# A change to a kernel

A Trainium2 kernel in Tile. Each change is traced through the code before it is run; then its result is given, and at the end why.

## The inputs

From the reference program:

~~~python
D_MODEL = 1024
BATCH = 1
SEQ = 2048
DEPTH = 1
CHUNK = 64
Q_BLOCK = 128
MEM_LEN = 256
FOX_HEAD_DIM = 64
FOX_WIDTH = 3 * D_MODEL // 8
FOX_HEADS = FOX_WIDTH // FOX_HEAD_DIM
MLSTM_HEADS = 4
MLSTM_WIDTH = 3 * D_MODEL // 8
MLSTM_HEAD_DIM = MLSTM_WIDTH // MLSTM_HEADS
MEM_HEADS = 4
MEM_WIDTH = D_MODEL // 4
MEM_HEAD_DIM = MEM_WIDTH // MEM_HEADS
MIX_WIDTH = FOX_WIDTH + MLSTM_WIDTH + MEM_WIDTH
CONV_WIDTH = 4
LN_EPS = 1e-5
DEEPNORM_ALPHA = (2.0 * DEPTH) ** 0.25
DEEPNORM_BETA = (8.0 * DEPTH) ** -0.25
IN_SPLITS = (FOX_WIDTH, FOX_WIDTH, FOX_WIDTH, FOX_HEADS, FOX_WIDTH,
             MLSTM_WIDTH, MLSTM_WIDTH, MLSTM_WIDTH, MLSTM_HEADS, MLSTM_HEADS, MLSTM_WIDTH, MLSTM_WIDTH,
             MEM_WIDTH, MEM_WIDTH)
IN_COLS = sum(IN_SPLITS)
kernel_name = "fox_mlstm_memory_hybrid_deepnorm"
_first_inputs = setup_inputs
~~~

The reference program's inputs, by name, type and shape:

~~~text
x: float32 [1, 2048, 1024]
mem: float32 [1, 256, 1024]
w_in: float32 [1, 1024, 3982]
fox_f_bias: float32 [1, 6]
mlstm_conv_w: float32 [1, 4, 768]
mlstm_conv_b: float32 [1, 768]
mlstm_i_bias: float32 [1, 4]
mlstm_f_bias: float32 [1, 4]
mlstm_norm_g: float32 [1, 384]
w_mem_kv: float32 [1, 1024, 512]
w_out: float32 [1, 1024, 1024]
ln_g: float32 [1, 1024]
ln_b: float32 [1, 1024]
~~~

## The kernel

This version passes the check below.

~~~python
import math
from contextlib import ExitStack
import numpy as np
import concourse.bass as bass
import concourse.tile as tile
from concourse import mybir
from concourse.masks import make_identity
from concourse._compat import with_exitstack
F32 = mybir.dt.float32
F32R = mybir.dt.float32r
BF16 = mybir.dt.bfloat16
AF = mybir.ActivationFunctionType
ALU = mybir.AluOpType
AX = mybir.AxisListType
PSUM = bass.MemoryType.PSUM
DRAM = bass.MemoryType.DRAM
P = 128
D = 1024
T = 2048
KT = D // P
BLK = 512
NBLK = T // BLK
FH, FD = 6, 64
LH, LD = 4, 96
LW = LH * LD
MH = 4
NMEM = 256
EPS = 1e-5
ALPHA = 2.0 ** 0.25
NEG = -1e30
KAPPA_INV = 4.0 * math.sqrt(LD)
O_FQ, O_FK, O_FV, O_FF, O_FZ = 0, 384, 768, 1152, 1158
O_MQ, O_MK, O_MV, O_MI, O_MF, O_MO, O_MZ = 1542, 1926, 2310, 2694, 2698, 2702, 3086
O_RQ, O_RZ = 3470, 3726
def _cols():
    r = lambda a, n: list(range(a, a + n))
    groups = [r(O_FF, 6) + r(O_MF, 4) + r(O_MI, 4) + r(O_RZ, 256)]
    groups += [r(O_RQ, 128), r(O_RQ + 128, 128)]
    groups += [r(O_MQ + 128 * j, 128) for j in range(3)]
    groups += [r(O_MK + 128 * j, 128) for j in range(3)]
    rows = r(O_MV, LW) + r(O_MO, LW) + r(O_MZ, LW)
    groups += [rows[288 * j:288 * (j + 1)] for j in range(4)]
    for p in range(FH // 2):
        for h in (2 * p, 2 * p + 1):
            groups.append(r(O_FQ + 64 * h, 64) + r(O_FK + 64 * h, 64))
        groups.append(r(O_FV + 128 * p, 128) + r(O_FZ + 128 * p, 128))
    return groups
GROUPS = _cols()
G_GATE, G_RQ, G_LQK, G_LROW, G_FOX = 0, 1, 3, 9, 13
MGROUPS = [list(range(0, 128)), list(range(128, 256)), list(range(256, 512))]
def _offsets(groups):
    off, o = [], 0
    for g in groups:
        off.append(o)
        o += KT * len(g)
    return off, o
W_OFF, W_TOT = _offsets(GROUPS)
M_OFF, M_TOT = _offsets(MGROUPS)
@with_exitstack
def kernel_body(ctx: ExitStack, tc: tile.TileContext, xt, x, wg, memt, wm, wo, cw, gb, ng, lg, lb, out):
    nc = tc.nc
    PE, ACT, DVE, POOL, SP = nc.tensor, nc.scalar, nc.vector, nc.gpsimd, nc.sync
    def pool(name, bufs, space=None):
        kw = {"space": space} if space is not None else {}
        return ctx.enter_context(tc.tile_pool(name=name, bufs=bufs, **kw))
    cp = pool("const", 1)
    sp = pool("sb", 2)
    pp = pool("ps", 1, PSUM)
    dp = pool("dram", 1, DRAM)
    BUFS = dict(x=16, raw=3, w=5, kb=5, qb=3, v=8, p=2, ph=2, pl=3, acc=2, ot=1, zs=4, tz=2, y=2,
                ta=6, cst=2, st=2, mx=2, pj=2, o=1, ms=1, sm=3, gs=6)
    n = [0]
    def sb(shape, dt, tag, name=None):
        n[0] += 1
        return sp.tile(shape, dt, tag=tag, name=f"{name or tag}_{n[0]}", bufs=BUFS[tag])
    def ps(tag):
        n[0] += 1
        return pp.tile([P, 512], F32, tag=tag, name=f"{tag}_{n[0]}", bufs=BUFS[tag])
    def const(shape, dt, name):
        return cp.tile(shape, dt, tag=name, name=name)
    def dram(shape, dt, name):
        return dp.tile(shape, dt, tag=name, name=name)
    mm = PE.matmul
    def dma(out, in_):
        fix = lambda a: a.bitcast(F32) if a.dtype == F32R else a
        SP.dma_start(out=fix(out), in_=fix(in_))
    ident = const([P, P], F32, "ident")
    make_identity(nc, ident)
    ident_r = const([P, P], F32R, "ident_r")
    DVE.tensor_copy(ident_r, ident)
    ident_b = const([P, P], BF16, "ident_b")
    DVE.tensor_copy(ident_b, ident)
    stack2 = const([P, 64], F32, "stack2")
    DVE.tensor_tensor(stack2, ident[:, 0:64], ident[:, 64:128], op=ALU.add)
    twos = const([P, 1], F32, "twos")
    POOL.memset(twos, 2.0)
    mrow_b = const([P, P], BF16, "mrow_b")
    POOL.memset(mrow_b, 0.0)
    POOL.affine_select(mrow_b, mrow_b, pattern=[[-1, P]], compare_op=ALU.is_ge, fill=NEG, base=0,
                       channel_multiplier=1)
    mcol_b = const([P, 2, P], BF16, "mcol_b")
    POOL.memset(mcol_b[:, 0, :], NEG)
    POOL.memset(mcol_b[:, 1, :], 0.0)
    POOL.affine_select(mcol_b[:, 1, :], mcol_b[:, 1, :], pattern=[[1, P]], compare_op=ALU.is_ge, fill=NEG,
                       base=0, channel_multiplier=-1)
    ones_c = const([FH, 1], F32, "ones_c")
    POOL.memset(ones_c, 1.0)
    mhalf = const([P, LH], F32, "mhalf")
    POOL.memset(mhalf, -0.5)
    gb_sb = const([P, 14], F32, "gb_sb")
    dma(out=gb_sb, in_=gb.partition_broadcast(P))
    ng_sb = const([P, LW], F32, "ng_sb")
    cw_sb = const([P, 6, 5], F32, "cw_sb")
    zero_r = const([2, NMEM], F32R, "zero_r")
    POOL.memset(zero_r.bitcast(F32), 0.0)
    tail = const([P, 6, 3], F32, "tail")
    POOL.memset(tail, 0.0)
    cc = const([FH, 1], F32, "ccarry")
    POOL.memset(cc, 0.0)
    mcar = const([LH, 1], F32, "mcarry")
    POOL.memset(mcar, 0.0)
    NKM, NQM = 5, 3
    KMB = [const([P, BLK], F32R, f"km{i}") for i in range(NKM)]
    QMB = [const([P, BLK], F32R, f"qm{i}") for i in range(NQM)]
    for t_ in KMB + QMB:
        POOL.memset(t_.bitcast(F32)[64:68, :], 1.0)
    rot = {"k": 0, "q": 0}
    def km_next():
        rot["k"] += 1
        return KMB[(rot["k"] - 1) % NKM]
    def qm_next():
        rot["q"] += 1
        return QMB[(rot["q"] - 1) % NQM]
    qk_scr = [dram([2 * LW, BLK], F32, f"qk_scr{b}") for b in range(NBLK)]
    row_scr = [dram([P, LH * 97 + 2 * LW], F32, f"row_scr{t}") for t in range(T // P)]
    c_scr = [dram([FH, 2, BLK], F32, f"c_scr{b}") for b in range(NBLK)]
    m_scr = [dram([LH, BLK], F32, f"m_scr{b}") for b in range(NBLK)]
    d_scr = [dram([LH, 4], F32, f"d_scr{b}") for b in range(NBLK)]
    y_scr = [dram([BLK, D], F32, f"y_scr{b}") for b in range(NBLK)]
    km_scr = {}
    kb_scr = {}
    v_scr = {}
    def split(raw, dst_hi, dst_lo):
        ACT.copy(dst_hi, raw)
        DVE.tensor_tensor(dst_lo, raw, dst_hi.bitcast(F32), op=ALU.subtract)
    def load_w(src, off, ncol):
        hi, lo = [], []
        nk = 8 if ncol == 128 else 4
        for k0 in range(0, KT, nk):
            raw = sb([P, 1152], F32, "raw")
            dma(out=raw[:, 0:nk * ncol], in_=src[:, off + k0 * ncol:off + (k0 + nk) * ncol])
            h = sb([P, 1152], F32R, "w", "wh")
            l = sb([P, 1152], F32R, "w", "wl")
            split(raw[:, 0:nk * ncol], h[:, 0:nk * ncol], l[:, 0:nk * ncol])
            hi.append(h)
            lo.append(l)
        def acc(part, k):
            t_ = (hi if part == 0 else lo)[k // nk]
            return t_[:, (k % nk) * ncol:(k % nk + 1) * ncol]
        return acc
    xs = {}
    def load_x(b):
        hi, lo = [], []
        for k0 in range(0, KT, 2):
            raw = sb([P, 1152], F32, "raw")
            dma(out=raw[:, 0:1024], in_=xt[b, :, k0 * BLK:(k0 + 2) * BLK])
            h = sb([P, 1024], F32R, "x", "xh")
            l = sb([P, 1024], F32R, "x", "xl")
            split(raw[:, 0:1024], h, l)
            hi.append(h)
            lo.append(l)
        xs[b] = lambda part, k: (hi if part == 0 else lo)[k // 2][:, (k % 2) * BLK:(k % 2 + 1) * BLK]
    PASSES = ((0, 0), (0, 1), (1, 0))
    def proj_cols(w, xa, nfree=BLK):
        t_ = ps("pj")
        for k in range(KT):
            for i, (a, b) in enumerate(PASSES):
                mm(t_[:, 0:nfree], w(a, k), xa(b, k), start=(k == 0 and i == 0), stop=(k == KT - 1 and i == 2))
        return t_
    def proj_rows(w, xa, c0, dst):
        for k in range(KT):
            for i, (a, b) in enumerate(PASSES):
                mm(dst, xa(a, k)[:, c0:c0 + P], w(b, k), start=(k == 0 and i == 0), stop=(k == KT - 1 and i == 2))
    def make_q(src):
        qm, qb = qm_next(), sb([P, BLK], F32R, "qb")
        ACT.activation(qm[0:64, :], src, AF.Copy, scale=0.125)
        DVE.scalar_tensor_tensor(qb[64:128, :], src, 0.125, qm[0:64, :].bitcast(F32), op0=ALU.mult,
                                 op1=ALU.subtract)
        dma(out=qb[0:64, :], in_=qm[0:64, :])
        return qm, qb
    def make_k(src, nk, lo_part):
        km, kb = km_next(), sb([P, BLK], F32R, "kb")
        ACT.copy(kb[64:128, 0:nk], src)
        if lo_part:
            ACT.copy(km[0:64, 0:nk], src)
            DVE.tensor_tensor(kb[0:64, 0:nk], src, km[0:64, 0:nk].bitcast(F32), op=ALU.subtract)
        else:
            DVE.tensor_tensor(kb[0:64, 0:nk], src, kb[64:128, 0:nk].bitcast(F32), op=ALU.subtract)
            dma(out=km[0:64, 0:nk], in_=kb[64:128, 0:nk])
        return km, kb
    def att_max(it):
        qm, ks, diag = it["qm"], it["ks"], it["diag"]
        npc = len(ks)
        m4 = sb([P, 4], F32, "sm", "m4")
        if not diag:
            km = ks[0][0]
            for s2 in range(2):
                t_ = ps("mx")
                for s in range(2):
                    mm(t_[:, s * 256:(s + 1) * 256], qm[0:64, (2 * s2 + s) * P:(2 * s2 + s + 1) * P],
                       km[0:64, 0:NMEM], start=True, stop=True)
                DVE.tensor_reduce(m4[:, 2 * s2:2 * s2 + 2], t_.rearrange("p (s k) -> p s k", s=2), axis=AX.X,
                                  op=ALU.max)
        else:
            mp = sb([P, 4, NBLK], F32, "sm", "mp")
            for s in range(4):
                for i, (km, kb, nk) in enumerate(ks):
                    dg = i == npc - 1
                    t_ = ps("mx")
                    ncol = (s + 1) * P if dg else BLK
                    w_ = max(256, ncol)
                    mm(t_[:, 0:w_], qm[0:66, s * P:(s + 1) * P], km[0:66, 0:w_], start=True, stop=not dg)
                    if dg:
                        mm(t_[:, s * P:(s + 1) * P], ident_b, mrow_b, start=False, stop=True)
                    DVE.reduce_max(mp[:, s, i:i + 1], t_[:, 0:ncol], axis=AX.X)
            if npc > 1:
                DVE.reduce_max(m4, mp[:, :, 0:npc], axis=AX.X)
            else:
                m4 = mp[:, :, 0]
        r8 = sb([P, 2, 4], F32R, "sm", "r8")
        DVE.tensor_scalar(r8[:, 0, :], m4, -1.0, None, op0=ALU.mult)
        DVE.scalar_tensor_tensor(r8[:, 1, :], m4, -1.0, r8[:, 0, :].bitcast(F32), op0=ALU.mult, op1=ALU.subtract)
        t_ = ps("ms")
        PE.transpose(t_.bitcast(F32R)[0:8, 0:P], r8.rearrange("p a b -> p (a b)"), ident_r)
        rr = sb([8, P], F32R, "sm", "rr")
        DVE.tensor_copy(rr, t_[0:8, 0:P])
        for i in range(2):
            dma(out=qm[66 + i:67 + i, :], in_=rr[4 * i:4 * i + 4, :])
    def att_sum(it):
        qm, qb, ks, diag, vget = it["qm"], it["qb"], it["ks"], it["diag"], it["v"]
        o = ps("o")
        chunks = []
        for i in reversed(range(len(ks))):
            km, kb, nk = ks[i]
            dg = diag and i == len(ks) - 1
            for j in range(nk // P):
                chunks.append((km, kb, j, i, min(j * P, 256) if dg else 0, dg))
        hold = diag and len(ks) == 1
        acc = None
        for ci, (km, kb, j, i, q0, dg) in enumerate(chunks):
            nq = BLK - q0
            last = ci == len(chunks) - 1
            st = ps("st")
            kc = slice(j * P, (j + 1) * P)
            mm(st[:, 0:nq], km[0:68, kc], qm[0:68, q0:BLK], start=True, stop=False)
            if dg and j < 3:
                mm(st[:, 0:P], ident_b, mcol_b[:, 1, :], start=False, stop=False)
            elif dg:
                mm(st[:, 0:256], ident_b, mcol_b.rearrange("p a b -> p (a b)"), start=False, stop=False)
            mm(st[:, 0:nq], kb[:, kc], qb[:, q0:BLK], start=False, stop=True)
            p_ = sb([P, BLK], F32, "acc" if ci == 0 else "p")
            ph = sb([P, BLK], F32R, "ph")
            pl = sb([P, BLK], F32R, "pl")
            ACT.activation(p_[:, 0:nq], st[:, 0:nq], AF.Exp)
            ACT.copy(ph[:, 0:nq], p_[:, 0:nq])
            DVE.tensor_tensor(pl[:, 0:nq], p_[:, 0:nq], ph[:, 0:nq].bitcast(F32), op=ALU.subtract)
            v_ = vget(i, j)
            mm(o[:, q0:BLK], v_, ph[:, 0:nq], start=(ci == 0), stop=False)
            if hold and ci == 0:
                held = (v_, pl)
            else:
                mm(o[:, q0:BLK], v_, pl[:, 0:nq], start=False, stop=last and not hold)
            if ci == 0:
                acc = p_
            else:
                POOL.tensor_tensor(acc[:, q0:BLK], acc[:, q0:BLK], p_[:, 0:nq], op=ALU.add)
        if hold:
            mm(o, held[0], held[1], start=False, stop=True)
        ot = sb([P, BLK], F32, "ot")
        ACT.copy(ot, o)
        t_ = ps("ms")
        for s in range(4):
            mm(t_[:, s * 64:(s + 1) * 64], ot[:, s * P:(s + 1) * P], stack2, start=True, stop=True)
        for s in range(4):
            mm(t_[:, 256 + s:257 + s], acc[:, s * P:(s + 1) * P], twos, start=True, stop=True)
        rec = sb([P, 4], F32, "sm", "rec")
        DVE.reciprocal(rec, t_[:, 256:260])
        yt = it["y"]
        DVE.tensor_tensor(yt, t_[:, 0:256].rearrange("p (s d) -> p s d", s=4),
                          rec.unsqueeze(2).broadcast_to([P, 4, 64]), op=ALU.mult)
        DVE.tensor_tensor(yt, yt, it["zs"], op=ALU.mult)
    def put_y(b, col, ytile, w_):
        dma(out=y_scr[b][:, col:col + w_].rearrange("(s p) c -> p s c", p=P), in_=ytile)
    def gates(hf, g14):
        f10 = g14[:, :, 0:10]
        def small(name):
            return sb([P, 8, 10], F32, "gs", name)
        nx, ax, e, z2, h_ = (small(s) for s in ("nx", "ax", "e", "z2", "hh"))
        z = ax
        DVE.tensor_scalar(nx, f10, 0.0, None, op0=ALU.min)
        DVE.scalar_tensor_tensor(ax, f10, -1.0, f10, op0=ALU.mult, op1=ALU.max)
        ACT.activation(e, ax, AF.Exp, scale=-1.0)
        DVE.tensor_scalar(z, e, 2.0, None, op0=ALU.add)
        DVE.reciprocal(z2, z)
        DVE.tensor_tensor(z, e, z2, op=ALU.mult)
        DVE.tensor_tensor(z2, z, z, op=ALU.mult)
        DVE.tensor_scalar(h_, z2, 1.0 / 17.0, None, op0=ALU.mult)
        for d_ in (15, 13, 11, 9, 7, 5, 3):
            DVE.scalar_tensor_tensor(h_, h_, 1.0 / d_, z2, op0=ALU.add, op1=ALU.mult)
        DVE.scalar_tensor_tensor(h_, h_, 1.0, z, op0=ALU.add, op1=ALU.mult)
        res = []
        lsps = []
        for bi in range(2):
            lsp = sb([P, 4, 68], F32, "tz", "lsp")
            bs = slice(4 * bi, 4 * bi + 4)
            POOL.memset(lsp, 0.0)
            DVE.scalar_tensor_tensor(lsp[:, :, 0:6], h_[:, bs, 0:6], -2.0, nx[:, bs, 0:6], op0=ALU.mult, op1=ALU.add)
            DVE.scalar_tensor_tensor(lsp[:, :, 32:36], h_[:, bs, 6:10], -2.0, nx[:, bs, 6:10], op0=ALU.mult,
                                     op1=ALU.add)
            DVE.tensor_copy(lsp[:, :, 64:68], g14[:, bs, 10:14])
            lsps.append(lsp)
        for bi in range(2):
            b = 2 * hf + bi
            lsp = lsps[bi]
            t_ = ps("ms")
            for s in range(4):
                PE.transpose(t_[0:68, s * P:(s + 1) * P], lsp[:, s, :], ident)
            crow = sb([FH, BLK], F32, "ta", "crow")
            DVE.tensor_tensor_scan(crow, ones_c.broadcast_to([FH, BLK]), t_[0:6, :], cc, op0=ALU.mult, op1=ALU.add)
            DVE.tensor_copy(cc, crow[:, BLK - 1:BLK])
            nch = sb([FH, BLK], F32R, "ta", "nch")
            ncl = sb([FH, BLK], F32R, "ta", "ncl")
            DVE.tensor_scalar(nch, crow, -1.0, None, op0=ALU.mult)
            DVE.scalar_tensor_tensor(ncl, crow, -1.0, nch.bitcast(F32), op0=ALU.mult, op1=ALU.subtract)
            dma(out=c_scr[b][:, 0, :], in_=nch)
            dma(out=c_scr[b][:, 1, :], in_=ncl)
            v3 = lambda a: a.rearrange("p (c t) -> p c t", t=P)
            ends = lambda a: v3(a)[:, :, P - 1:P]
            bc = lambda a: a.broadcast_to([LH, 4, P])
            qrow = sb([P, BLK], F32, "ta", "qrow")
            POOL.memset(qrow, 0.0)
            lf = sb([LH, BLK], F32, "ta", "lf")
            ACT.copy(lf, t_[32:36, :])
            br = sb([LH, BLK], F32, "ta", "br")
            for s in range(4):
                cs = slice(s * P, (s + 1) * P)
                DVE.tensor_tensor_scan(br[:, cs], ones_c[0:LH].broadcast_to([LH, P]), lf[:, cs], 0.0, op0=ALU.mult,
                                       op1=ALU.add)
            ii = lf
            ACT.copy(ii, t_[64:68, :])
            ar = qrow[0:4, :]
            DVE.tensor_tensor(ar, ii, br, op=ALU.subtract)
            ml = lf
            for s in range(4):
                cs = slice(s * P, (s + 1) * P)
                DVE.tensor_tensor_scan(ml[:, cs], ar[:, cs], ar[:, cs], -3e38, op0=ALU.max, op1=ALU.max)
            mc = sb([LH, 5, 1], F32, "sm", "mc")
            DVE.tensor_copy(mc[:, 0, :], mcar)
            DVE.tensor_tensor_scan(mc[:, 1:5, 0], ends(ml)[:, :, 0], ends(br)[:, :, 0], mc[:, 0, :], op0=ALU.max,
                                   op1=ALU.add)
            DVE.tensor_copy(mcar, mc[:, 4, :])
            mt = ml
            DVE.tensor_tensor(v3(mt), v3(ml), bc(mc[:, 0:4, :]), op=ALU.max)
            DVE.tensor_tensor(v3(qrow[32:36, :]), bc(mc[:, 0:4, :]), v3(mt), op=ALU.subtract)
            DVE.scalar_tensor_tensor(qrow[64:68, :], br, -1.0, mt, op0=ALU.mult, op1=ALU.subtract)
            DVE.tensor_tensor(v3(qrow[96:100, :]), v3(ar), bc(ends(mt)), op=ALU.subtract)
            nm = br
            DVE.tensor_scalar(nm, mt, -1.0, None, op0=ALU.mult)
            dma(out=m_scr[b][:, :], in_=nm)
            de = sb([LH, 4], F32, "sm", "de")
            DVE.tensor_tensor(de, mc[:, 0:4, 0], ends(mt)[:, :, 0], op=ALU.subtract)
            ACT.activation(de, de, AF.Exp)
            dma(out=d_scr[b][:, :], in_=de)
            t2 = ps("ms")
            for s in range(4):
                PE.transpose(t2[:, s * P:(s + 1) * P], qrow[:, s * P:(s + 1) * P], ident)
            t2v = t2.rearrange("p (s q c) -> p s q c", s=4, q=4)
            acol = cp.tile([P, 4, 4], F32, tag=f"acol{b % 2}", name=f"acol{b}")
            exq = cp.tile([P, 4, 3, 4], F32, tag=f"exq{b % 2}", name=f"exq{b}")
            DVE.tensor_copy(acol, t2v[:, :, 0, 0:4])
            ACT.activation(exq, t2v[:, :, 1:4, 0:4], AF.Exp)
            dec = cp.tile([P, LH, 4], F32, tag=f"dec{b % 2}", name=f"dec{b}")
            dma(out=dec.rearrange("p h c -> p (h c)"),
                         in_=d_scr[b].rearrange("h c -> (h c)").unsqueeze(0).broadcast_to([P, LH * 4]))
            res.append((acol, exq, dec))
        return res
    cstate = [None]
    c0 = sb([LD, LH, 97], F32, "cst")
    POOL.memset(c0, 0.0)
    cstate[0] = c0
    def ml_cols(j, b, w):
        t_ = proj_cols(w, xs[b])
        u = sb([P, 516], F32, "ta", "u")
        DVE.tensor_copy(u[:, 0:3], tail[:, j, :])
        ACT.copy(u[:, 3:515], t_)
        DVE.tensor_copy(tail[:, j, :], u[:, 512:515])
        v_ = sb([P, 516], F32, "ta", "cv")
        ACT.activation(v_[:, 0:512], t_, AF.Identity, scale=cw_sb[:, j, 3:4], bias=cw_sb[:, j, 4:5])
        for i in range(3):
            DVE.scalar_tensor_tensor(v_[:, 0:512], u[:, i:i + 512], cw_sb[:, j, i:i + 1], v_[:, 0:512], op0=ALU.mult,
                                     op1=ALU.add)
        ACT.activation(u[:, 0:512], v_[:, 0:512], AF.Tanh, scale=0.5)
        DVE.scalar_tensor_tensor(v_[:, 0:512], u[:, 0:512], 1.0, v_[:, 0:512], op0=ALU.add, op1=ALU.mult)
        dma(out=qk_scr[b][j * P:(j + 1) * P, :], in_=v_[:, 0:512])
    def ml_rows(g, tt, w):
        b, s = tt // 4, tt % 4
        t_ = ps("pj")
        proj_rows(w, xs[b], s * P, t_[:, 0:288])
        lo_, hi_ = 288 * g, 288 * (g + 1)
        stg = sb([P, 292], F32, "tz", "stg")
        a, e = max(lo_, 0), min(hi_, LW)
        if a < e:
            nh = (e - a) // LD
            h0 = a // LD
            vv = stg[:, 0:nh * 97].rearrange("p (h e) -> p h e", e=97)
            POOL.memset(vv[:, :, 96:97], 1.0)
            ACT.copy(vv[:, :, 0:96], t_[:, 0:nh * LD].rearrange("p (h e) -> p h e", e=LD))
            dma(out=row_scr[tt][:, h0 * 97:(h0 + nh) * 97], in_=stg[:, 0:nh * 97])
        a, e = max(lo_, LW), min(hi_, 2 * LW)
        if a < e:
            c = slice(a - lo_, e - lo_)
            o_ = sb([P, 292], F32, "tz", "stg")
            ACT.activation(o_[:, 0:e - a], t_[:, c], AF.Tanh, scale=0.5)
            DVE.tensor_scalar(o_[:, 0:e - a], o_[:, 0:e - a], 0.5, 0.5, op0=ALU.mult, op1=ALU.add)
            dma(out=row_scr[tt][:, 388 + a - LW:388 + e - LW], in_=o_[:, 0:e - a])
        a, e = max(lo_, 2 * LW), min(hi_, 3 * LW)
        if a < e:
            c = slice(a - lo_, e - lo_)
            o_ = sb([P, 292], F32, "tz", "stg")
            ACT.activation(o_[:, 0:e - a], t_[:, c], AF.Tanh, scale=0.5)
            DVE.scalar_tensor_tensor(o_[:, 0:e - a], o_[:, 0:e - a], 1.0, t_[:, c], op0=ALU.add, op1=ALU.mult)
            dma(out=row_scr[tt][:, 772 + a - 2 * LW:772 + e - 2 * LW], in_=o_[:, 0:e - a])
    def ml_chunk(tt, cols):
        b, s = tt // 4, tt % 4
        acol, exq, dec = cols
        qk = sb([LD, 8, P], F32, "raw", "qk")
        dma(out=qk, in_=qk_scr[b][:, s * P:(s + 1) * P].rearrange("(m d) t -> d m t", d=LD))
        rw = sb([P, 1156], F32, "raw", "rows")
        dma(out=rw, in_=row_scr[tt][:, :])
        dd = sb([P, LH, P], F32, "ta", "dd")
        dma(out=dd, in_=m_scr[b][:, s * P:(s + 1) * P].unsqueeze(0).broadcast_to([P, LH, P]))
        vv = rw[:, 0:388].rearrange("p (h e) -> p h e", e=97)
        so = rw[:, 388:772].rearrange("p (h e) -> p h e", e=LD)
        gz = rw[:, 772:1156]
        for h in range(LH):
            ACT.activation(dd[:, h, :], dd[:, h, :], AF.Exp, bias=acol[:, s, h:h + 1])
        POOL.affine_select(dd, dd, pattern=[[0, LH], [1, P]], compare_op=ALU.is_ge, fill=0.0, base=0,
                           channel_multiplier=-1)
        st = ps("st")
        for h in range(LH):
            mm(st[:, h * P:(h + 1) * P], qk[:, 4 + h, :], qk[:, h, :], start=True, stop=True)
        DVE.tensor_tensor(dd, st.rearrange("p (h t) -> p h t", h=LH), dd, op=ALU.mult)
        kt = ps("ms")
        for h in range(LH):
            PE.transpose(kt[:, h * LD:(h + 1) * LD], qk[:, 4 + h, :], ident[0:LD, 0:LD])
        kr = sb([P, LH, LD], F32, "ta", "kr")
        ACT.copy(kr.rearrange("p h d -> p (h d)"), kt[:, 0:LW])
        vw = sb([P, LH, 97], F32, "ta", "vw")
        POOL.tensor_tensor(vw, vv, exq[:, s, 2, :].unsqueeze(2).broadcast_to([P, LH, 97]), op=ALU.mult)
        a1 = ps("mx")
        for h in range(LH):
            mm(a1[:, h * 97:(h + 1) * 97], dd[:, h, :], vv[:, h, :], start=True, stop=True)
        a2 = ps("mx")
        cs = cstate[0]
        for h in range(LH):
            mm(a2[:, h * 97:(h + 1) * 97], qk[:, h, :], cs[:, h, :], start=True, stop=True)
        a3 = ps("ms")
        for h in range(LH):
            mm(a3[0:LD, h * 97:(h + 1) * 97], kr[:, h, :], vw[:, h, :], start=True, stop=True)
        cn = sb([LD, LH, 97], F32, "cst")
        for h in range(LH):
            DVE.scalar_tensor_tensor(cn[:, h, :], cs[:, h, :], dec[0:LD, h, s:s + 1], a3[0:LD, h * 97:(h + 1) * 97],
                                     op0=ALU.mult, op1=ALU.add)
        cstate[0] = cn
        nd = sb([P, LH, 97], F32, "ta", "nd")
        ACT.copy(nd.rearrange("p h e -> p (h e)"), a1[:, 0:388])
        for h in range(LH):
            DVE.scalar_tensor_tensor(nd[:, h, :], a2[:, h * 97:(h + 1) * 97], exq[:, s, 0, h:h + 1], nd[:, h, :],
                                     op0=ALU.mult, op1=ALU.add)
        ab = sb([P, LH, 1], F32, "sm", "ab")
        DVE.scalar_tensor_tensor(ab, nd[:, :, 96:97], -1.0, nd[:, :, 96:97], op0=ALU.mult, op1=ALU.max)
        rc = sb([P, LH, 1], F32, "sm", "rc")
        DVE.scalar_tensor_tensor(ab, exq[:, s, 1, :].unsqueeze(2), KAPPA_INV, ab, op0=ALU.mult, op1=ALU.max)
        DVE.reciprocal(rc, ab)
        st6 = sb([P, LH, 6], F32, "sm", "st6")
        mv = sb([P, LH, 2], F32, "sm", "mv")
        hg = so
        for h in range(LH):
            DVE.scalar_tensor_tensor(hg[:, h, :], nd[:, h, 0:LD], rc[:, h, :], so[:, h, :], op0=ALU.mult, op1=ALU.mult)
            DVE.bn_stats(st6[:, h, :], hg[:, h, :])
        for h in range(LH):
            DVE.bn_aggr(mv[:, h, :], st6[:, h, :])
        rs = sb([P, LH], F32, "sm", "rs")
        DVE.tensor_scalar(rs, mv[:, :, 1], EPS, 4.0, op0=ALU.add, op1=ALU.mult)
        rs2 = sb([P, LH], F32, "sm", "rs2")
        POOL.tensor_tensor(rs2, rs, mhalf, op=ALU.pow)
        POOL.tensor_tensor(gz, gz, ng_sb, op=ALU.mult)
        for h in range(LH):
            DVE.tensor_scalar(hg[:, h, :], hg[:, h, :], mv[:, h, 0:1], rs2[:, h:h + 1], op0=ALU.subtract,
                              op1=ALU.mult)
        yl = sb([P, LW], F32, "y", "yl")
        DVE.tensor_tensor(yl, hg.rearrange("p h e -> p (h e)"), gz, op=ALU.mult)
        dma(out=y_scr[b][s * P:(s + 1) * P, LW:2 * LW], in_=yl)
    def mem_setup():
        mh, ml_ = [], []
        for k0 in range(0, KT, 4):
            mraw = sb([P, 1152], F32, "raw")
            dma(out=mraw[:, 0:1024], in_=memt[:, k0 * NMEM:(k0 + 4) * NMEM])
            h = sb([P, 1024], F32R, "x", "mh")
            l = sb([P, 1024], F32R, "x", "mlo")
            split(mraw[:, 0:1024], h, l)
            mh.append(h)
            ml_.append(l)
        xa = lambda part, k: (mh if part == 0 else ml_)[k // 4][:, (k % 4) * NMEM:(k % 4 + 1) * NMEM]
        res = []
        for g in range(2):
            w = load_w(wm, M_OFF[g], 128)
            t_ = proj_cols(w, xa, NMEM)
            for hh in range(2):
                km, kb = make_k(t_[64 * hh:64 * hh + 64, 0:NMEM], NMEM, hh == 0)
                dma(out=km[64:66, 0:NMEM], in_=zero_r)
                h = 2 * g + hh
                km_scr["m", h] = dram([66, NMEM], F32, f"mkm{h}")
                kb_scr["m", h] = dram([P, NMEM], F32, f"mkb{h}")
                dma(out=km_scr["m", h][:, :], in_=km[0:66, 0:NMEM])
                dma(out=kb_scr["m", h][:, :], in_=kb[:, 0:NMEM])
                res.append((km, kb))
        w = load_w(wm, M_OFF[2], 256)
        t_ = ps("pj")
        for c in range(2):
            proj_rows(w, xa, c * P, t_[:, c * 256:(c + 1) * 256])
        vt = []
        for g in range(2):
            v_ = sb([P, 2, 2, P], F32R, "v")
            src = t_.rearrange("p (c g h d) -> p g c h d", c=2, g=2, h=2)[:, g]
            ACT.copy(v_[:, :, :, 0:64], src)
            DVE.tensor_tensor(v_[:, :, :, 64:128], src, v_[:, :, :, 0:64].bitcast(F32), op=ALU.subtract)
            v_scr["m", g] = dram([P, 512], F32, f"mv{g}")
            dma(out=v_scr["m", g][:, :], in_=v_.rearrange("p a b c -> p (a b c)"))
            vt.append(v_)
        return res, vt
    def mem_reload():
        res, vt = [], []
        for h in range(MH):
            km, kb = km_next(), sb([P, BLK], F32R, "kb")
            dma(out=km[0:66, 0:NMEM], in_=km_scr["m", h][:, :])
            dma(out=kb[:, 0:NMEM], in_=kb_scr["m", h][:, :])
            res.append((km, kb))
        for g in range(2):
            v_ = sb([P, 2, 2, P], F32R, "v")
            dma(out=v_.rearrange("p a b c -> p (a b c)"), in_=v_scr["m", g][:, :])
            vt.append(v_)
        return res, vt
    pend = []
    def push(it):
        att_max(it)
        pend.append(it)
        while len(pend) > 1:
            flush1()
    def flush1():
        it = pend.pop(0)
        att_sum(it)
        if it["done"] is not None:
            it["done"]()
    def flush():
        while pend:
            flush1()
    def gate_rows(src, dst, tz):
        ACT.activation(tz, src, AF.Tanh, scale=0.5)
        DVE.scalar_tensor_tensor(dst, tz, 1.0, src, op0=ALU.add, op1=ALU.mult)
    first = [True]
    def half(hf):
        b0 = 2 * hf
        mk, mvt = mem_setup() if hf == 0 else mem_reload()
        wgate = None
        for b in (b0, b0 + 1):
            load_x(b)
            if wgate is None:
                wgate = load_w(wg, W_OFF[G_GATE], len(GROUPS[G_GATE]))
        if first[0]:
            dma(out=ng_sb, in_=ng.partition_broadcast(P))
            dma(out=cw_sb, in_=cw.rearrange("p (j c) -> p j c", j=6))
            first[0] = False
        g14 = sb([P, 8, 14], F32, "gs", "g14")
        mz = {}
        for bi in range(2):
            for g in range(2):
                mz[bi, g] = sb([P, 4, P], F32, "zs")
            for s in range(4):
                t_ = ps("pj")
                proj_rows(wgate, xs[b0 + bi], s * P, t_[:, 0:270])
                DVE.tensor_tensor(g14[:, 4 * bi + s, :], t_[:, 0:14], gb_sb, op=ALU.add)
                tz = sb([P, 256], F32, "tz")
                ACT.activation(tz, t_[:, 14:270], AF.Tanh, scale=0.5)
                for g in range(2):
                    DVE.scalar_tensor_tensor(mz[bi, g][:, s, :], tz[:, g * P:(g + 1) * P], 1.0,
                                             t_[:, 14 + g * P:14 + (g + 1) * P], op0=ALU.add, op1=ALU.mult)
        cols = gates(hf, g14)
        wq = [load_w(wg, W_OFF[G_RQ + g], 128) for g in range(2)]
        for g in range(2):
            for bi in range(2):
                t_ = proj_cols(wq[g], xs[b0 + bi])
                yt = sb([P, 4, P], F32, "y")
                for hh in range(2):
                    qm, qb = make_q(t_[64 * hh:64 * hh + 64, :])
                    km, kb = mk[2 * g + hh]
                    push(dict(qm=qm, qb=qb, ks=[(km, kb, NMEM)], diag=False,
                              v=lambda i, j, hh=hh, g=g: mvt[g][:, j, hh, :],
                              y=yt[:, :, hh * 64:hh * 64 + 64], zs=mz[bi, g][:, :, hh * 64:hh * 64 + 64],
                              done=(lambda b=b0 + bi, g=g, yt=yt: put_y(b, 768 + 128 * g, yt, 128)) if hh else None))
        for j in range(6):
            w = load_w(wg, W_OFF[G_LQK + j], 128)
            for bi in range(2):
                ml_cols(j, b0 + bi, w)
        flush()
        for g in range(4):
            w = load_w(wg, W_OFF[G_LROW + g], 288)
            for tt in range(8):
                ml_rows(g, 8 * hf + tt, w)
        chunk = [0]
        def next_chunk():
            if chunk[0] < 8:
                ml_chunk(8 * hf + chunk[0], cols[chunk[0] // 4])
                chunk[0] += 1
        for pr in range(FH // 2):
            gi = G_FOX + 3 * pr
            w = load_w(wg, W_OFF[gi + 2], 256)
            vt, zs = [], []
            for bi in range(2):
                z_ = sb([P, 4, P], F32, "zs")
                zs.append(z_)
                for s2 in range(2):
                    t_ = ps("pj")
                    for s in range(2):
                        proj_rows(w, xs[b0 + bi], (2 * s2 + s) * P, t_[:, s * 256:(s + 1) * 256])
                    tv = t_.rearrange("p (s c) -> p s c", s=2)
                    v_ = sb([P, 2, 2, P], F32R, "v")
                    src = tv[:, :, 0:128].rearrange("p s (h d) -> p s h d", h=2)
                    ACT.copy(v_[:, :, :, 0:64], src)
                    DVE.tensor_tensor(v_[:, :, :, 64:128], src, v_[:, :, :, 0:64].bitcast(F32), op=ALU.subtract)
                    vt.append(v_)
                    tz = sb([P, 2, P], F32, "tz")
                    gate_rows(tv[:, :, 128:256], z_[:, 2 * s2:2 * s2 + 2, :], tz)
            if hf == 0:
                for i, v_ in enumerate(vt):
                    v_scr[pr, i] = dram([P, 512], F32, f"v_scr{pr}_{i}")
                    dma(out=v_scr[pr, i][:, :], in_=v_.rearrange("p a b c -> p (a b c)"))
                vall = vt
            else:
                old = []
                for i in range(4):
                    v_ = sb([P, 2, 2, P], F32R, "v")
                    dma(out=v_.rearrange("p a b c -> p (a b c)"), in_=v_scr[pr, i][:, :])
                    old.append(v_)
                vall = old + vt
            ys = {}
            for hh in range(2):
                h = 2 * pr + hh
                w = load_w(wg, W_OFF[gi + hh], 128)
                ks = []
                if hf == 1:
                    flush()
                    for b in range(2):
                        km, kb = km_next(), sb([P, BLK], F32R, "kb")
                        dma(out=km[0:66, :], in_=km_scr[h, b][:, :])
                        dma(out=kb, in_=kb_scr[h, b][:, :])
                        ks.append((km, kb, BLK))
                for bi in range(2):
                    b = b0 + bi
                    t_ = proj_cols(w, xs[b])
                    qm, qb = make_q(t_[0:64, :])
                    km, kb = make_k(t_[64:128, :], BLK, False)
                    dma(out=km[64:66, :], in_=c_scr[b][h])
                    if hf == 0:
                        km_scr[h, b] = dram([66, BLK], F32, f"km_scr{h}_{b}")
                        kb_scr[h, b] = dram([P, BLK], F32, f"kb_scr{h}_{b}")
                        dma(out=km_scr[h, b][:, :], in_=km[0:66, :])
                        dma(out=kb_scr[h, b][:, :], in_=kb)
                    ks = ks + [(km, kb, BLK)]
                    if hh == 0:
                        ys[bi] = sb([P, 4, P], F32, "y")
                    push(dict(qm=qm, qb=qb, ks=list(ks), diag=True,
                              v=lambda i, j, hh=hh, va=vall: va[2 * i + j // 2][:, j % 2, hh, :],
                              y=ys[bi][:, :, hh * 64:hh * 64 + 64], zs=zs[bi][:, :, hh * 64:hh * 64 + 64],
                              done=(lambda b=b, pr=pr, yt=ys[bi]: put_y(b, 128 * pr, yt, 128)) if hh else None))
                next_chunk()
                if h % 3 == 2:
                    next_chunk()
        flush()
        while chunk[0] < 8:
            next_chunk()
    half(0)
    half(1)
    lg_sb = sb([P, 1152], F32, "raw", "lg")[:, 0:D]
    lb_sb = sb([P, 1152], F32, "raw", "lb")[:, 0:D]
    dma(out=lg_sb, in_=lg.partition_broadcast(P))
    dma(out=lb_sb, in_=lb.partition_broadcast(P))
    wh, wl = [], []
    for k in range(KT):
        raw = sb([P, 1152], F32, "w", "wraw")
        dma(out=raw[:, 0:D], in_=wo[:, k * D:(k + 1) * D])
        h = sb([P, 1024], F32R, "x", "woh")
        l = sb([P, 1024], F32R, "x", "wol")
        split(raw[:, 0:D], h, l)
        wh.append(h)
        wl.append(l)
    for tt in range(T // P):
        yr = sb([P, 1152], F32, "w", "yr")
        dma(out=yr[:, 0:D], in_=y_scr[tt // 4][(tt % 4) * P:(tt % 4 + 1) * P, :])
        xr = sb([P, 1152], F32, "w", "xr")
        dma(out=xr[:, 0:D], in_=x[tt * P:(tt + 1) * P, :])
        yh = [sb([P, 4, P], F32R, "ph", "yh") for _ in range(2)]
        yl = [sb([P, 4, P], F32R, "pl", "ylo") for _ in range(2)]
        for g in range(2):
            t_ = ps("st")
            for k in range(4):
                PE.transpose(t_[:, k * P:(k + 1) * P], yr[:, (4 * g + k) * P:(4 * g + k + 1) * P], ident)
            tv = t_.rearrange("p (k t) -> p k t", k=4)
            ACT.copy(yh[g], tv)
            DVE.tensor_tensor(yl[g], tv, yh[g].bitcast(F32), op=ALU.subtract)
        ya = lambda part, k: (yh if part == 0 else yl)[k // 4][:, k % 4, :]
        st = sb([P, 2, 6], F32, "sm", "lst")
        zz = xr[:, 0:D]
        for g in range(2):
            t_ = ps("pj")
            cs = slice(g * 512, (g + 1) * 512)
            for k in range(KT):
                for i, (a, b) in enumerate(PASSES):
                    mm(t_, ya(a, k), (wh if b == 0 else wl)[k][:, cs], start=(k == 0 and i == 0),
                       stop=(k == KT - 1 and i == 2))
            DVE.scalar_tensor_tensor(zz[:, cs], zz[:, cs], ALPHA, t_, op0=ALU.mult, op1=ALU.add)
            DVE.bn_stats(st[:, g, :], zz[:, cs])
        mv = sb([P, 2], F32, "sm", "lmv")
        DVE.bn_aggr(mv, st.rearrange("p a b -> p (a b)"))
        va = sb([P, 1], F32, "sm", "lva")
        DVE.tensor_scalar(va, mv[:, 1:2], EPS, None, op0=ALU.add)
        rs = sb([P, 1], F32, "sm", "lrs")
        POOL.tensor_tensor(rs, va, mhalf[:, 0:1], op=ALU.pow)
        DVE.tensor_scalar(zz, zz, mv[:, 0:1], rs, op0=ALU.subtract, op1=ALU.mult)
        POOL.tensor_tensor(zz, zz, lg_sb, op=ALU.mult)
        POOL.tensor_tensor(zz, zz, lb_sb, op=ALU.add)
        dma(out=out[tt * P:(tt + 1) * P, :], in_=zz)
def _layout(inputs):
    f = lambda n: np.asarray(inputs[n])
    x = f("x")[0]
    a = {}
    a["xt"] = np.ascontiguousarray(x.reshape(NBLK, BLK, KT, P).transpose(0, 3, 2, 1)).reshape(NBLK, P, KT * BLK)
    a["x"] = np.ascontiguousarray(x)
    w = f("w_in")[0].reshape(KT, P, -1)
    a["wg"] = np.concatenate([w[:, :, g].transpose(1, 0, 2).reshape(P, -1) for g in GROUPS], axis=1)
    a["memt"] = np.ascontiguousarray(f("mem")[0].reshape(NMEM, KT, P).transpose(2, 1, 0)).reshape(P, KT * NMEM)
    wm = f("w_mem_kv")[0].reshape(KT, P, -1)
    a["wm"] = np.concatenate([wm[:, :, g].transpose(1, 0, 2).reshape(P, -1) for g in MGROUPS], axis=1)
    a["wo"] = np.ascontiguousarray(f("w_out")[0].reshape(KT, P, D).transpose(1, 0, 2)).reshape(P, KT * D)
    cw = np.concatenate([f("mlstm_conv_w")[0], f("mlstm_conv_b")], axis=0)
    a["cw"] = np.ascontiguousarray(cw.reshape(5, 6, P).transpose(2, 1, 0)).reshape(P, 30)
    a["gb"] = np.concatenate([f("fox_f_bias")[0], f("mlstm_f_bias")[0], f("mlstm_i_bias")[0]])
    a["ng"] = np.ascontiguousarray(f("mlstm_norm_g")[0])
    a["lg"] = np.ascontiguousarray(f("ln_g")[0])
    a["lb"] = np.ascontiguousarray(f("ln_b")[0])
    return a
_INS = ["xt", "x", "wg", "memt", "wm", "wo", "cw", "gb", "ng", "lg", "lb"]
def kernel(**inputs):
    import concourse.bacc as _bacc
    from concourse.bass_utils import run_bass_kernel_spmd as _run
    laid = _layout(inputs)
    nc = _bacc.Bacc("TRN2", target_bir_lowering=False, num_devices=1)
    arrays, args = {}, []
    for name in _INS:
        arr = np.ascontiguousarray(laid[name])
        arrays[f"in_{name}_dram"] = arr
        args.append(nc.dram_tensor(f"in_{name}_dram", arr.shape, mybir.dt.from_np(arr.dtype),
                                   kind="ExternalInput").ap())
    args.append(nc.dram_tensor("out_0_dram", (T, D), F32, kind="ExternalOutput").ap())
    with tile.TileContext(nc) as tc:
        kernel_body(tc, *args)
    r = _run(nc, [arrays], core_ids=[0])
    return r.results[0]["out_0_dram"].reshape(1, T, D)
~~~

## The check

Each version is built for the chip and then run in the instruction-level simulator with its race detector on. The run must end, and the outputs must be finite and agree with the reference within bounds. A version can fail by a data race, a semaphore race, a deadlock, NaN or inf, wrong values, a read of memory that it has not written, or a refusal by the build. The simulator fills memory that was never written with NaN and refuses most reads of bytes that still belong to an earlier tile. Tile gives a tile its slot at its first write; tiles of one tag take their slots in the order in which the code first writes them, while other ready work may be reordered; a deadlock over slots is found when the kernel is built. The race detector takes semaphore waits and drains, with what follows from them, as order. Queue order serves between TensorE's matmuls and transposes, except in the row-tile case below; on another engine it does not order a compute instruction's write after an earlier compute instruction's read, whatever the distance. It also counts as data races, when nothing orders them, two engines on one PSUM bank and 32-partition quadrant, reads included; two matmuls from different row tiles of one tiling mode into one bank and quadrant; and two Pool instructions in which different Q7 cores both read or both write the same 16 partitions, the cores being counted from each operand's start partition. A wait on an engine's compute instruction covers its earlier compute instructions. Most reads of SBUF or PSUM bytes last written under another tensor's name are refused, padding included.

## Change 1, to the kernel above

~~~diff
--- before.py
+++ after.py
@@ -568,7 +568,23 @@
     def gate_rows(src, dst, tz):
         ACT.activation(tz, src, AF.Tanh, scale=0.5)
         DVE.scalar_tensor_tensor(dst, tz, 1.0, src, op0=ALU.add, op1=ALU.mult)
-    first = [True]
+    fill = []
+    cols = {}
+    def lcol_group(hf, j):
+        w = load_w(wg, W_OFF[G_LQK + j], 128)
+        for bi in range(2):
+            ml_cols(j, 2 * hf + bi, w)
+    def lrow_group(hf, g):
+        w = load_w(wg, W_OFF[G_LROW + g], 288)
+        for tt in range(8):
+            ml_rows(g, 8 * hf + tt, w)
+    credit = [0.0]
+    def spend(amount):
+        credit[0] += amount
+        while fill and credit[0] >= fill[0][0]:
+            cost, fn = fill.pop(0)
+            credit[0] -= cost
+            fn()
     def half(hf):
         b0 = 2 * hf
         mk, mvt = mem_setup() if hf == 0 else mem_reload()
@@ -577,10 +593,9 @@
             load_x(b)
             if wgate is None:
                 wgate = load_w(wg, W_OFF[G_GATE], len(GROUPS[G_GATE]))
-        if first[0]:
+        if hf == 0:
             dma(out=ng_sb, in_=ng.partition_broadcast(P))
             dma(out=cw_sb, in_=cw.rearrange("p (j c) -> p j c", j=6))
-            first[0] = False
         g14 = sb([P, 8, 14], F32, "gs", "g14")
         mz = {}
         for bi in range(2):
@@ -595,11 +610,14 @@
                 for g in range(2):
                     DVE.scalar_tensor_tensor(mz[bi, g][:, s, :], tz[:, g * P:(g + 1) * P], 1.0,
                                              t_[:, 14 + g * P:14 + (g + 1) * P], op0=ALU.add, op1=ALU.mult)
-        cols = gates(hf, g14)
-        wq = [load_w(wg, W_OFF[G_RQ + g], 128) for g in range(2)]
+        cols[hf] = gates(hf, g14)
+        fill.extend([(FC, lambda j=j: lcol_group(hf, j)) for j in range(6)])
+        fill.extend([(FR, lambda g=g: lrow_group(hf, g)) for g in range(4)])
+        fill.extend([(FM, lambda c=c: ml_chunk(8 * hf + c, cols[hf][c // 4])) for c in range(8)])
         for g in range(2):
+            w = load_w(wg, W_OFF[G_RQ + g], 128)
             for bi in range(2):
-                t_ = proj_cols(wq[g], xs[b0 + bi])
+                t_ = proj_cols(w, xs[b0 + bi])
                 yt = sb([P, 4, P], F32, "y")
                 for hh in range(2):
                     qm, qb = make_q(t_[64 * hh:64 * hh + 64, :])
@@ -608,20 +626,7 @@
                               v=lambda i, j, hh=hh, g=g: mvt[g][:, j, hh, :],
                               y=yt[:, :, hh * 64:hh * 64 + 64], zs=mz[bi, g][:, :, hh * 64:hh * 64 + 64],
                               done=(lambda b=b0 + bi, g=g, yt=yt: put_y(b, 768 + 128 * g, yt, 128)) if hh else None))
-        for j in range(6):
-            w = load_w(wg, W_OFF[G_LQK + j], 128)
-            for bi in range(2):
-                ml_cols(j, b0 + bi, w)
-        flush()
-        for g in range(4):
-            w = load_w(wg, W_OFF[G_LROW + g], 288)
-            for tt in range(8):
-                ml_rows(g, 8 * hf + tt, w)
-        chunk = [0]
-        def next_chunk():
-            if chunk[0] < 8:
-                ml_chunk(8 * hf + chunk[0], cols[chunk[0] // 4])
-                chunk[0] += 1
+                    spend(WM)
         for pr in range(FH // 2):
             gi = G_FOX + 3 * pr
             w = load_w(wg, W_OFF[gi + 2], 256)
@@ -683,14 +688,16 @@
                               v=lambda i, j, hh=hh, va=vall: va[2 * i + j // 2][:, j % 2, hh, :],
                               y=ys[bi][:, :, hh * 64:hh * 64 + 64], zs=zs[bi][:, :, hh * 64:hh * 64 + 64],
                               done=(lambda b=b, pr=pr, yt=ys[bi]: put_y(b, 128 * pr, yt, 128)) if hh else None))
-                next_chunk()
-                if h % 3 == 2:
-                    next_chunk()
+                    spend(WF[hf][bi])
+        if hf == 0:
+            spend(sum(c for c, f_ in fill[:-8]))
         flush()
-        while chunk[0] < 8:
-            next_chunk()
+    FC, FR, FM = 10.0, 23.0, 4.0
+    WM = 8.0
+    WF = ((8.0, 12.0), (16.0, 20.0))
     half(0)
     half(1)
+    spend(1e9)
     lg_sb = sb([P, 1152], F32, "raw", "lg")[:, 0:D]
     lb_sb = sb([P, 1152], F32, "raw", "lb")[:, 0:D]
     dma(out=lg_sb, in_=lg.partition_broadcast(P))
~~~

### Trace

1. The diff, hunk by hunk.
   - Hunk 1: adds the queue `fill`, the dict `cols`, `lcol_group` (one 128-column `load_w`, two `ml_cols`), `lrow_group` (one 288-column `load_w`, eight `ml_rows`), and `credit`/`spend`. Tags: `w`, `raw`, `pj`, `ta`, `tz`.
   - Hunk 2: `first[0]` becomes `hf == 0` for the `ng_sb`/`cw_sb` DMAs.
   - Hunk 3: queues 6 column groups, 4 row groups and 8 chunks; the two `wq` loads become one load per `g`.
   - Hunk 4: drops the straight-line mLSTM block, its `flush()` and `next_chunk`; adds `spend(WM)` after each memory push.
   - Hunk 5: `spend(WF[hf][bi])` after each fox push, inside the `bi` loop; the remaining row and column groups are spent at the end of half 0; constants; a final `spend(1e9)`. Tags include `w`, `y`, `cst`, `pj`.

2. Names and closures. `FC, FR, FM`, `WM` and `WF` are assigned in `kernel_body` before `half(0)`, so the free variables resolve. The lambdas bind `j`, `g` and `c` by default argument and take `hf` from their own call of `half`, which does not change afterwards. `cols[hf]` is stored before any of them runs. No name is unbound.

3. Hunk 2. `hf == 0` holds exactly once, on the first call, and both DMAs precede the first `ml_cols` and `ml_chunk`. The behaviour is the same.

4. Credit by hand, memory part of half 0. Credit starts at 0, each of 8 pushes adds 8, and the head costs 10.
   - Push 1: 8, nothing. Push 2: 16, column group 0 runs, 6 left. Push 3: 14, group 1, 4. Push 4: 12, group 2, 2. Push 5: 10, group 3, 0. Push 6: 8. Push 7: 16, group 4, 6. Push 8: 14, group 5, 4.
   - The queue head is now a row group at 23, with credit 4.

5. Slots of `w` (5) in the memory part. At push 2 (g=0, bi=0, hh=1) the `w` of this `g` is still needed by bi=1. A 128-column load has `nk = 8`, one trip, hence one `wh` and one `wl`: 2 tiles. `lcol_group` loads another 2. That makes 4 of 5, so this place fits. At push 5 (g=1, bi=0) it is 2 + 2 again.

6. Do the memory pushes hold `pj` too long? `t_` of `proj_cols` is live for both `make_q` calls. At the hh=0 spend it is still wanted by the hh=1 `make_q`. The column groups run inside (push 5) then use the other `pj` slot one after another: two tiles through one free slot. The `ml_cols` evacuations do not depend on the held tile, so they drain. It is slower but not circular.

7. Credit through the fox part of half 0, `WF[0] = (8, 12)`, starting at 4.
   - h=0: bi=0 gives 12; bi=1 gives 24, row group 0 runs, 1 left.
   - h=1: bi=0 gives 9; bi=1 gives 21.
   - h=2: bi=0 gives 29, which is ≥ 23, so row group 1 runs at bi=0, 6 left.
   - h=2, bi=1: 18. h=3: bi=0 gives 26, row group 2, 3 left; bi=1 gives 15. h=4: bi=0 gives 23, row group 3, 0 left; bi=1 gives 12, three chunks. h=5: bi=0 gives 8, two chunks.

8. Row group 0 at h=0, bi=1. The fox `w` had its last reader in `proj_cols` of bi=1, earlier in the code. Its two slots come free without anything from the row group. This trip is sound.

9. Row group 1 at h=2, bi=0 (pr=1, hh=0). Which `w` tiles are live?
   - `w = load_w(wg, W_OFF[gi + hh], 128)` holds 2 tiles. Its remaining readers are the 24 matmuls of `t_ = proj_cols(w, xs[b])` for bi=1, which come after this spend.
   - `lrow_group` does `load_w(wg, W_OFF[G_LROW + g], 288)`. Here `nk = 4`, so `range(0, 8, 4)` makes two trips, each with `wh` and `wl`: 4 tiles.
   - 2 + 4 = 6 against `w=5`. hi[0], lo[0] and hi[1] get slots 3, 4 and 5; lo[1] has none.

10. Could the scheduler escape by running the bi=1 projection ahead of `ml_rows`? That projection must first-write a `pj` tile, and tiles of one tag are first written in code order. The eight `pj` tiles of row group 1 come before it. `pj` has 2 slots. The first `ml_rows` tile can take its matmuls for k=0..3, but k=4 in pass (0,1) reads lo[1] through `w(b, k)`, since `t_ = (hi if part == 0 else lo)[k // nk]`. It cannot finish, so it is not evacuated and not released. The second tile sticks in the same way, and the third has no slot. The bi=1 tile, ninth in line, is never reached.

11. Could one of hi[0], lo[0], hi[1] be released for lo[1]? All three are read by the last row tile, tt=7, which needs its own `pj` slot. Earlier `w` tiles have already ended: the 256-column load's `proj_rows` and the previous groups depend on nothing later. The cycle is closed: lo[1] waits for the fox `w`, whose release waits for the bi=1 `proj_cols`, which waits for `pj` tiles that need lo[1].

12. The old code loaded row groups after the memory part, where no other `w` tile was wanted afterwards, so 4 of 5 sufficed. That separation is gone.

13. Remaining places: `y` (2 slots). At h=5, bi=0 (hh=1) two chunks run. The push just before flushed hh=0, bi=1, so `ys[1]` has its first write and waits for its hh=1 half. `ys[0]` waits for the pending item. `yl` of `ml_chunk` is a third `y` tile and is first written before the `put_y` of either. The readers that would free `ys[0]` lie in an `att_sum` after the chunk. That `att_sum` adds no new `y` tile, but its `st` and `ms` tiles follow those of the chunk. The chunk's PSUM tiles do not wait for `yl`, so the later work may run ahead and free `ys[0]`. This place is not certain to lock.

14. State order. `cstate` and `tail` stay in queue order: groups j ascending, blocks ascending, chunks 0 to 7. All of half 0's column and row groups are spent before half 1 reloads `xs`, and chunks 8 to 15 queue behind any left over. No value changes.

15. Weighing. The slot cycle in steps 9 to 11 follows from fixed counts and holds on every schedule; row groups 2 and 3 at bi=0 repeat it. Races or wrong values would need a run that gets past the build. The forecast is a deadlock over the `w` slots, tied to `pj`, found when the kernel is built.

Verdict before the run: it deadlocks (chance of passing: 4 in 100).

### Result

The version deadlocked.

~~~text
DeadlockException: Deadlock detected!
Tile wl_586_3350 (needed by I-3352, InstTensorTensor from kernel.py::145) is waiting for a slot of tag 'w' of pool 'sb' (bufs=5); all of that tag's slots are held by wh_530_3155, wh_582_3343, wh_585_3349, wl_531_3156, wl_583_3344.
Tile raw_702_3955 (needed by I-3956, InstDMACopy from kernel.py::86) is waiting for a slot of tag 'raw' of pool 'sb' (bufs=3); all of that tag's slots are held by raw_584_3347, raw_648_3763, raw_699_3949.
Tile pj_593_3419 (needed by I-3420, InstMatmult from kernel.py::183) is waiting for a slot of tag 'pj' of pool 'ps' (bufs=2); all of that tag's slots are held by pj_587_3353, pj_590_3386.
If the tiles on a line above must be live at the same time, raise bufs= for their tag or give some of them another tag.
  line 782, in kernel: with tile.TileContext(nc) as tc:
~~~

## Trying a fix

Steps 9 to 11 found it: wh_530 and wl_531 are the fox weights; wh_582, wl_583 and wh_585 fill the five w slots, wl_586 waits, and pj_587 and pj_590 hold both pj slots. The spend must follow the bi loop, after the last fox projection.

~~~diff
--- before.py
+++ after.py
@@ -689,5 +689,5 @@
                               y=ys[bi][:, :, hh * 64:hh * 64 + 64], zs=zs[bi][:, :, hh * 64:hh * 64 + 64],
                               done=(lambda b=b, pr=pr, yt=ys[bi]: put_y(b, 128 * pr, yt, 128)) if hh else None))
-                    spend(WF[hf][bi])
+                spend(sum(WF[hf]))
         if hf == 0:
             spend(sum(c for c, f_ in fill[:-8]))
~~~

No fox weight has a reader after the spend, so a row group's four w tiles fit. Half 0 runs row groups at h=0, 2, 3, 4, three chunks at h=4 and five at h=5, ending at credit 0, so no chunk outlives its acol and exq slots. In half 1 all work ends by h=3. At each spend at most one y slot is held, which leaves yl one. The mid-half flush stays removed: in half 1 the ninth v tile waits for the pending memory item, which can run ahead. Chance of passing: 84 in 100.

The patched version passed the check.

The run confirms that the build gets past the `w` slots and that outputs agree; it was not run on a chip. The patch cures the fault and gives up the separate spend between the two fox pushes. "The spend must follow the bi loop" is too strong: a spend of the whole sum kept inside the loop, under `if bi == 1:`, has the same order. In half 1 it is the tenth `v` tile, not the ninth, that waits for the pending memory item: the two memory tiles and the first six fox tiles fill the eight slots, the ninth can take the slot of `mvt[0]`, whose last reader was flushed earlier in the code, and the pending item reads `mvt[1]`. The forecast's account of `v` and `y` was not tested separately.

## Why change 1 failed

The deciding rule, from the check's description and the message, is that a tag has `bufs` slots and its tiles are first written in code order. A tile whose last reader lies behind the inserted work counts towards `w=5`, and it can be released early only if that reader's own PSUM tile need not wait behind the inserted ones. In the original kernel, row groups were loaded where no later reader wanted another `w` tile.

On a chip. The build stops while the instructions are being ordered, so no program exists and nothing reaches a chip.

The trace in hindsight. Steps 9 to 11 decided it. Step 6 names only push 5 for the column groups run while `t_` is held, but by step 4 they also run at the hh=0 spends of pushes 3 and 7, where the same argument applies. Step 13's doubt over `y` stays open for the failing version, since its build stopped at the deadlock over `w`. In the patched version the fox spend follows both pushes, so at an odd head `put_y` of `ys[0]` already stands earlier in the code and only `ys[1]` is pending, which is not the arrangement that step 13 described.

To carry over. When queued work is moved into a loop whose later trips still read a tile loaded outside it, add the live tiles of that tag to those the inserted work needs, and check whether the releasing reader's own PSUM tile is first written after the inserted ones.
